# A change to a kernel

A Trainium2 kernel in raw Bass. Each change is traced through the code before it is run; then its result is given, and at the end why.

## The inputs

From the reference program:

~~~python
D_MODEL = 1024
BATCH = 1
SEQ = 512
DEPTH = 1
CTX_LEN = 256
GRID_W = 64
EPS = 1e-6
NEG_INF = -1e30
GDN_HEADS = 4
GDN_DK = 128
GDN_DV = 128
GDN_QKV = GDN_HEADS * (2 * GDN_DK + GDN_DV)
GDN_WIDTH = GDN_HEADS * GDN_DV
SHORT_CONV = 5
CHUNK = 64
ATT_HEADS = 8
ATT_KV_HEADS = 2
ATT_GROUP = ATT_HEADS // ATT_KV_HEADS
ATT_HD = 64
ATT_WIDTH = ATT_HEADS * ATT_HD
ATT_KV_WIDTH = ATT_KV_HEADS * ATT_HD
WINDOW = 128
ATT_BLOCK = 128
ROPE_BASE = 10000.0
AXIS_DIM = ATT_HD // 2
STATE_SIZES = (GDN_QKV, 2 * GDN_HEADS, 2 * GDN_HEADS, ATT_KV_WIDTH, ATT_KV_WIDTH)
REST_SIZES = (GDN_WIDTH, ATT_WIDTH, ATT_WIDTH, D_MODEL, D_MODEL)
N_STATE = GDN_QKV + 4 * GDN_HEADS + 2 * ATT_KV_WIDTH
N_IN = N_STATE + GDN_WIDTH + 2 * ATT_WIDTH + 2 * D_MODEL
DEPTH_2 = 2
PLE_DIM = 256
D_MIX = D_MODEL
MLA_HEADS = 8
MLA_NOPE = 64
MLA_ROPE = 32
MLA_V = 64
Q_LORA = 256
KV_LORA = 128
DIL_HEADS = 8
DIL_HEAD_DIM = 64
DIL_CONFIGS = ((128, 1), (512, 4), (2048, 16))
D_FF = 2816
NEG = -1e30
def setup_inputs(seed=0):
    out = dict(first_inputs(seed))
    for name, value in second_inputs(seed + 1).items():
        if name != "x":
            out[name + "_2"] = value
    return out
def setup_inputs(seed=0):
    import zlib
    import numpy as np
    out = dict(_drawn_inputs(seed))
    spreads = {}
    factors = {'ctx': 2.717,
     'norm_w': 8.0,
     'b_mod': 5.661,
     'a_log': 2.91,
     'gdn_norm_w': 26.702,
     'q_norm_w': 8.0,
     'k_norm_w': 8.0,
     'sink': 8.0,
     'q_norm_2': 58.76,
     'kv_norm_2': 29.912,
     'group_out_norm_2': 26.24,
     'norm_gains_2': 5.724}
    for name, (base, spread) in spreads.items():
        noise = np.random.default_rng([zlib.crc32(name.encode()), seed]).standard_normal(out[name].shape)
        drawn = base * np.exp(spread * noise) if base else spread * noise
        out[name] = jnp.asarray(drawn.astype(out[name].dtype))
    for name, factor in factors.items():
        out[name] = (out[name] * factor).astype(out[name].dtype)
    return out
~~~

## The kernel

This version passes the check below. Parts that the changes do not touch are left out, as marked.

~~~python
import itertools
import math
from contextlib import ExitStack, contextmanager
import concourse.bass as bass
import numpy as np
from concourse import mybir
F32 = mybir.dt.float32
F32R = mybir.dt.float32r
I32 = mybir.dt.int32
ALU = mybir.AluOpType
ACT = mybir.ActivationFunctionType
AX = mybir.AxisListType.X
# ... lines 13 to 20 left out
HEADS = 4
# ... lines 22 to 572 left out
def spread_columns(kit, pe, columns, blocks, bank=1):
# ... lines 574 to 579 left out
        self.kit, self.src, self.width, self.blocks, self.bank = kit, src, width, width // P, bank
# ... lines 581 to 615 left out
        self.kit, self.g0, self.parts, self.bank, self.rows, self.pair = kit, g0, parts, bank, rows, turned_pair
# ... lines 617 to 843 left out
def heads_and_gates(kit, h, raw, tokens, heads, tables, loads, gate_cols, g):
# ... lines 845 to 853 left out
    items = ([(ka[:, a:b], 2, gain_k) for a, b in halves] + [(q[:, t], 1, P ** -0.5) for t in range(HEADS)]
             + [(k[:, t, a:b], 1, 1.0) for t in range(HEADS) for a, b in halves] + [(qb[:, t], 2, gain_q) for t in range(4)])
    width = [src.shape[-1] for src, _, _ in items]
# ... lines 857 to 860 left out
    first_row = lambda i: (i - batches[batch(i)][0]) * items[i][1]
    SIDE = ["a0", "a1", "v0", "v1", "v2", "v3", "v4", "v5", "ka", "k0", "k1", "k2", "k3", "q0", "q1", "k4", "k5", "q2", "q3"]
    with ExitStack() as ctx:
# ... lines 864 to 869 left out
        with stage(kit) as (block, sem):
# ... lines 871 to 909 left out
            def _(pe):
# ... lines 911 to 950 left out
                def spread_item(i):
                    groups, b = items[i][1], batch(i)
# ... lines 953 to 1038 left out
            def _(act):
                def square_items(first, last):
                    for i in range(first, last):
                        if i >= 4:
                            act.wait_ge(summed, i - 3)
                        act.activation(squares[:, i % 4, 0:width[i]], items[i][0], ACT.Square).then_inc(squared, 1)
# ... lines 1045 to 1103 left out
            def _(dve):
# ... lines 1105 to 1116 left out
                def scale(i):
                    src, _, gain = items[i]
# ... lines 1119 to 1131 left out
                    else:
                        dve.wait_ge(cleared, 1)
                        dve.tensor_tensor(q_wide[0:HD, r - 1], by_cos[0:HD, r % 2], by_sin[0:HD, r % 2], ALU.add)
                        dve.tensor_tensor(q_wide[HD:P, r + 3], by_cos[HD:P, r % 2], by_sin[HD:P, r % 2],
                                          ALU.add).then_inc(rotated, 1)
                dve.memset(single[:, :], 0.0).then_inc(selected, 1)
                dve.memset(paired[:, :], 0.0).then_inc(selected, 1)
                dve.wait_ge(selected, 2)
                dve.memset(single[:, 11:12], 1.0).then_inc(selected, 1)
                dve.memset(paired[0:HD, 6:7], 1.0)
                dve.memset(paired[HD:P, 7:8], 1.0).then_inc(selected, 1)
                dve.wait_ge(turned, 1)
                dve.tensor_copy(va[:, 0:4].rearrange("p c n -> p (c n)"), side_bank("a0")).then_inc(side_read, 1)
                dve.wait_ge(turned, 2)
                dve.tensor_copy(va[:, 4:6].rearrange("p c n -> p (c n)"), side_bank("a1")[:, 0:256])
                dve.tensor_copy(gates[:, :, :].rearrange("p c n -> p (c n)"), side_bank("a1")[:, 256:352]).then_inc(side_read, 1)
                kit.w_make_lo(dve, g0)
                copy_v(0)
                copy_v(1)
                kit.w_make_lo(dve, g0 + 1)
                copy_v(2)
                copy_v(3)
                inverse(0)
                for t in range(1, TILES):
                    if t == 2:
                        scale(0)
                        scale(1)
                    if 3 <= t <= 5:
                        scale(4 * t - 10)
                        scale(4 * t - 9)
                    if t + 1 < TILES:
                        kit.w_make_lo(dve, g0 + t + 1)
                    if t == 1:
                        copy_v(4)
                        copy_v(5)
                    if t == 2:
                        inverse(1)
                        rotate(0)
                        dve.wait_ge(side_read, 2)
                        dve.tensor_tensor(by_chunk(a[:, :]), gates[:, :, 8:16], over_chunks(kit.par("dt_bias")),
                                          ALU.add).then_inc(shifted, 1)
                        dve.wait_ge(shifted, 1)
                        dve.scalar_tensor_tensor(mag[:, :], a[:, :], -1.0, a[:, :], ALU.mult, ALU.max).then_inc(mag_ready, 1)
                    if 3 <= t <= 5:
                        scale(4 * t - 8)
                        scale(4 * t - 7)
                    if t == 3:
                        dve.wait_ge(exp_ready, 1)
                        then(dve.tensor_scalar(u[:, :], e[:, :], 1.0, None, ALU.add))
                        then(dve.tensor_scalar(less[:, :], u[:, :], 1.0, None, ALU.subtract))
                        then(dve.tensor_scalar(zero[:, :], less[:, :], 0.0, None, ALU.is_equal))
                        then(dve.tensor_tensor(less[:, :], less[:, :], zero[:, :], ALU.add))
                        then(dve.reciprocal(u_inv[:, :], less[:, :]))
                    if t == 5:
                        inverse(2)
                        dve.wait_ge(ln_ready, 1)
                        then(dve.tensor_tensor(u_inv[:, :], ln_u[:, :], u_inv[:, :], ALU.mult))
                        then(dve.tensor_tensor(u_inv[:, :], u_inv[:, :], zero[:, :], ALU.add))
                        then(dve.tensor_tensor(u_inv[:, :], u_inv[:, :], e[:, :], ALU.mult))
                    if t == 6:
                        then(dve.scalar_tensor_tensor(pos[:, :], a[:, :], 0.0, u_inv[:, :], ALU.max, ALU.add))
                        dve.wait_ge(rate_ready, 1)
                        then(dve.tensor_tensor(by_chunk(decay[:, :]), by_chunk(pos[:, :]), over_chunks(rate[:, :]), ALU.mult))
                        for d in range(2):
                            dve.tensor_scalar(g[:, d], by_chunk(decay[:, :])[:, :, 4 * d:4 * d + 4], -1.0, FADED,
                                              ALU.mult, ALU.max).then_inc(g_ready, 1)
                        scale(14)
                        scale(15)
                scale(16)
                scale(17)
                for r in range(1, 5):
                    rotate(r)
                dve.wait_ge(g_summed, 1)
                dve.tensor_copy(flat(big_g), kit.banks[SUMS][:, 0:48]).then_inc(sums_copied, 1)
                dve.wait_ge(sums_copied, 1)
                dve.wait_ge(ends_ready, 1)
                dve.tensor_tensor(rest[:, :], kit.banks[0][:, 0:48], flat(big_g), ALU.subtract).then_inc(rest_ready, 1)
                dve.wait_ge(exp_g_ready, 1)
                dve.wait_ge(beta_ready, 2)
                dve.tensor_tensor(flat(beta_exp_g), flat(exp_g), flat(beta), ALU.mult)
# ... lines 1212 to 1218 stand in the diff
    turned_by = lambda f: done_by(min(per * f + per + 1, n - 1)) + 1
    with ExitStack() as ctx:
        sb = lambda m, s: ctx.enter_context(kit.nc.sbuf_tensor("window_" + m, s, F32))
        s_buf, p_buf, p_turned = sb("scores", [P, ahead, 1 + widest]), sb("probs", [P, ahead, 1 + widest]), sb(
            "probs_t", [P, 2, widest])
        peak, neg_peak, total, inv = sb("peak", [P, 4]), sb("neg_peak", [P, 4]), sb("total", [P, 4]), sb("inv", [P, 4])
        with stage(kit) as (block, sem):
            scored, masked, peaked, sunk = sem("scored"), sem("masked"), sem("peaked"), sem("sunk")
            exped, turned, copied, summed, inverted, stored = (sem("exped"), sem("turned"), sem("copied"),
                                                               sem("summed"), sem("inverted"), sem("stored"))
            out_bank = lambda job: kit.banks[6 + job % 2]
            @block.tensor
            def _(pe):
                def score(i):
                    if i >= ahead:
                        pe.wait_ge(masked, i - ahead + 1)
                    it = items[i]
                    for k, at in it["pieces"]:
                        last = pe.matmul(kit.pairs[i % 2][:, at:at + k.shape[-1]], it["q"], k, start=True, stop=True)
                    last.then_inc(scored, 1)
                def turn(i):
                    pe.wait_ge(exped, i + 1)
                    if i >= 1:
                        pe.wait_ge(copied, i)
                    for b in range(len(items[i]["values"])):
                        last = pe.transpose(kit.pairs[2][:, b * P:(b + 1) * P],
                                            p_buf[:, i % ahead, 1 + b * P:1 + (b + 1) * P], kit.square("ident"))
                    last.then_inc(turned, 1)
                def weigh(i):
                    job = done_by(i) - 1
                    pe.wait_ge(copied, i + 1)
                    if job >= 2:
                        pe.wait_ge(stored, job - 1)
                    v = items[i]["values"]
                    for b in range(len(v)):
                        last = pe.matmul(out_bank(job)[:, 0:HD], p_turned[:, i % 2, b * P:(b + 1) * P], v[b],
                                         start=(b == 0), stop=(b == len(v) - 1))
                    last.then_inc(summed, 1)
                def features(f):
                    job = turned_by(f) - 1
                    pe.wait_ge(stored, max(job - 1, done_by(per * f + per - 1)))
                    for b in range(4):
                        last = pe.transpose(out_bank(job)[:, b * P:(b + 1) * P], o_tok[:, b, f * P:(f + 1) * P],
                                            kit.square("ident"))
                    last.then_inc(summed, 1)
                for i in range(n + lag + 2):
                    if i < n:
                        score(i)
                    if lag <= i < n + lag:
                        turn(i - lag)
                    w = i - lag - 2
                    if w >= 0:
                        weigh(w)
                        if w % per == 1 and w > per:
                            features(w // per - 1)
                    if i >= n:
                        idle_products(kit, pe, 5, 2)
                features(3)
            @block.vector
            def _(dve):
                def mask(i):
                    it = items[i]
                    dve.wait_ge(scored, i + 1)
                    if i >= ahead:
                        dve.wait_ge(exped, i - ahead + 1)
                    w = it["width"]
                    dve.tensor_tensor_reduce(s_buf[:, i % ahead, 1:1 + w], kit.pairs[i % 2][:, 0:w], it["mask"], it["scale"],
                                             NEG, ALU.add, ALU.max, peak[:, i % 4:i % 4 + 1]).then_inc(masked, 1)
                    dve.wait_ge(masked, i + 1)
                    floor = kit.par("sink", it["head"], it["head"] + 1)
                    dve.tensor_scalar(neg_peak[:, i % 4:i % 4 + 1], peak[:, i % 4:i % 4 + 1], floor, -1.0, ALU.max,
                                      ALU.mult).then_inc(peaked, 1)
                def invert(i):
                    dve.wait_ge(exped, i + 1)
                    if i >= 4:
                        dve.wait_ge(stored, done_by(i - 4))
                    dve.reciprocal(inv[:, i % 4:i % 4 + 1], total[:, i % 4:i % 4 + 1]).then_inc(inverted, 1)
                def store(i):
                    job = done_by(i) - 1
                    dve.wait_ge(summed, job + 1)
                    dve.wait_ge(inverted, i + 1)
                    dve.tensor_scalar(items[i]["out"], out_bank(job)[:, 0:HD], inv[:, i % 4:i % 4 + 1], None,
                                      ALU.mult).then_inc(stored, 1)
                def gate(f):
                    job = turned_by(f) - 1
                    dve.wait_ge(summed, job + 1)
                    dve.tensor_tensor(dst[:, f], out_bank(job), times[:, f], ALU.mult).then_inc(stored, 1)
                for i in range(n + ahead + 2):
                    if i < n:
                        mask(i)
                    if ahead - 1 <= i < n + ahead - 1:
                        invert(i - ahead + 1)
                    w = i - ahead - 2
                    if w >= 0:
                        store(w)
                        if w % per == 1 and w > per:
                            gate(w // per - 1)
                gate(3)
            @block.gpsimd
            def _(pool):
                for i, it in enumerate(items):
                    if i >= ahead:
                        pool.wait_ge(exped, i - ahead + 1)
                    pool.tensor_copy(s_buf[:, i % ahead, 0:1], kit.par("sink", it["head"], it["head"] + 1)).then_inc(sunk, 1)
            @block.scalar
            def _(act):
                def exp(i):
                    act.wait_ge(peaked, i + 1)
                    act.wait_ge(sunk, i + 1)
                    if i >= ahead:
                        act.wait_ge(turned, i - ahead + 1)
                    if i >= 4:
                        act.wait_ge(inverted, i - 3)
                    w = items[i]["width"]
                    act.activation(p_buf[:, i % ahead, 0:1 + w], s_buf[:, i % ahead, 0:1 + w], ACT.Exp,
                                   bias=neg_peak[:, i % 4:i % 4 + 1],
                                   accum_out=total[:, i % 4:i % 4 + 1]).then_inc(exped, 1)
                def copy(i):
                    act.wait_ge(turned, i + 1)
                    if i >= 2:
                        act.wait_ge(summed, done_by(i - 2))
                    w = items[i]["width"]
                    act.activation(p_turned[:, i % 2, 0:w], kit.pairs[2][:, 0:w], ACT.Copy).then_inc(copied, 1)
                for i in range(n + ahead):
                    if i >= ahead:
                        copy(i - ahead)
                    if i < n:
                        exp(i)
def delta_inverse(kit, q, k, gate_cols, levels, inverse, attend, q_dec):
    beta, big_g = gate_cols[0], gate_cols[1]
    nc = kit.nc
    H, STEPS = 64, LEVELS - 1
    with ExitStack() as ctx:
        sb = lambda n, s: ctx.enter_context(nc.sbuf_tensor("inv_" + n, s, F32))
        low, near, x_mat = sb("low", [P, 2, 512]), sb("near", [P, 2, 512]), sb("x", [P, 2, 4 * H])
        a_mat, a_far, b_mat = sb("a", [P, 2, 2, 4 * H]), sb("a_far", [P, 2, 4 * H]), sb("b", [P, 2, 2, 4 * H])
        u_mat, t_mat, beta_far = sb("u", [P, 2, 2, 4 * H]), sb("t", [P, 2, 2, 4 * H]), sb("beta_far", [P, NCH, HEADS])
        heads = lambda x: x.rearrange("p (h n) -> p h n", h=HEADS)
        column = lambda x, width: x[:, :, None].to_broadcast([P, HEADS, width])
# ... lines 1358 to 1947 left out
def first_block(kit):
    nc = kit.nc
    dram = kit.dram
    with ExitStack() as outer:
# ... lines 1952 to 1955 left out
        with ExitStack() as state:
# ... lines 1957 to 1962 left out
            with ExitStack() as attn:
# ... lines 1964 to 1991 left out
                with ExitStack() as heads_ctx:
                    o_tok = heads_ctx.enter_context(nc.sbuf_tensor("o_tok", [P, 4, 512], F32))
                    items = []
                    for h in range(8):
                        lane = slice(HD * (h // 4), HD * (h // 4) + HD)
                        for n in range(4):
# ... lines 1998 to 2002 left out
                            items.append(dict(
# ... lines 2004 to 2006 left out
                    window_attention(kit, items, o_tok, zb, yb)
# ... lines 2008 to 2152 left out
class Mixer:
# ... lines 2154 to 2163 left out
    def __init__(self, kit, layer, delta_gain, leave, b):
# ... lines 2165 to 2191 left out
        self.items = [(kind, h, n) for kind in range(2) for h, n in order]
# ... lines 2193 to 2229 left out
    def item(self, i):
        kind, h, n = self.items[i]
# ... lines 2232 to 2269 left out
    def pe(self, pe):
# ... lines 2271 to 2323 left out
        def score(i):
            kind, head, _ = self.items[i]
# ... lines 2326 to 2369 left out
        def turn(i):
# ... lines 2371 to 2373 left out
            for c in range(self.items[i][2] + 1):
# ... lines 2375 to 2537 left out
    def dve(self, dve):
# ... lines 2539 to 2602 left out
        def mask(i):
            kind, _, n = self.items[i]
# ... lines 2605 to 2717 left out
class Ple:
# ... lines 2719 to 2721 left out
        self.kit, self.before, self.e0, self.emb, self.sig = kit, before, kit.take(3), emb, sig
# ... lines 2723 to 2870 left out
    def dve(self, dve):
# ... lines 2872 to 2874 left out
        entry.dve_tiles(dve, {s: lambda g=g: kit.w_make_lo(dve, g) for s, g in makes.items()}, KD - 1)
# ... lines 2876 to 3069 left out
def kernel(**inputs):
    import concourse.bacc as bacc
    from concourse.bass_utils import run_bass_kernel_spmd
    x = {name: np.asarray(value) for name, value in inputs.items()}
# ... lines 3074 to 3078 left out
    dram = {n: nc.dram_tensor(f"in_{n}", a.shape, mybir.dt.from_np(a.dtype), kind="ExternalInput").ap()
            for n, a in arrays.items()}
    dram["out"] = nc.dram_tensor("out_0", (P, KD, SEQ), F32, kind="ExternalOutput").ap()
    program(nc, dram)
    r = run_bass_kernel_spmd(nc, [{f"in_{n}": a for n, a in arrays.items()}], core_ids=[0])
    out = r.results[0]["out_0"]
    return np.ascontiguousarray(out.transpose(2, 1, 0).reshape(1, SEQ, D))
~~~

## The check

Each version is built for the chip and then run in the instruction-level simulator with its race detector on. The run must end, and the outputs must be finite and agree with the reference within bounds. A version can fail by a data race, a semaphore race, a deadlock, NaN or inf, wrong values, a read of memory that it has not written, or a refusal by the build. The simulator fills memory that was never written with NaN and refuses most reads of bytes that still belong to an earlier tile.

## Change 1, to the kernel above

~~~diff
--- before.py
+++ after.py
@@ -1212,7 +1212,7 @@
                 modulated.dve_biased(dve, mod, 2)
                 dve.tensor_copy(kit.gate[:, :], mod[:, 0, :, 0])
 def window_attention(kit, items, o_tok, times, dst):
-    n, ahead, lag = len(items), 2, 1
+    n, ahead, lag = len(items), 2, 2
     per = n // 4
     widest = max(it["width"] for it in items)
     done_by = lambda i: i + 1 + sum(i >= per * f + per + 2 for f in range(3))
~~~

### Trace

1. The diff has one hunk. `lag` goes from 1 to 2 and `ahead` stays 2. On the PE queue, `turn(i - lag)` and `weigh(i - lag - 2)` move one trip later relative to `score(i)`, and the loop `range(n + lag + 2)` gains a trip. The guard `if i >= n: idle_products(kit, pe, 5, 2)` keeps its start and runs four times instead of three. Buffers concerned: `kit.pairs[0..2]`, `p_buf`, `p_turned`, `out_bank`. The DVE, ACT and Pool loops do not name `lag`.

2. Sizes: 8 heads × 4 blocks give n = 32, per = 8. `done_by(i)` = i+1, plus one from i = 10, 18 and 26. New PE order: score0; score1; score2, turn0; score3, turn1; score4, turn2, weigh0; and so on. weigh31 falls at trip 35, the last of range(36), so no item is dropped.

3. Does the start deadlock? score2 needs masked 1, and mask0 needs only score0. turn0 needs exped 1. ACT issues exp0, exp1, copy0, exp2, copy1, exp3, copy2, exp4. copy0 needs turned 1, given at trip 2. exp2 needs peaked 3; mask2 needs scored 3 and exped 1, both available. copy2 needs turned 3 and summed `done_by(0)` = 1. Trip 4 issues score4 (masked 3), turn2 (exped 3, copied 2) and weigh0 (copied 1), so copy2 proceeds. The start runs through.

4. In a middle trip i, copy(i-2) needs turn(i-2) and weigh(i-4), both issued in PE trip i. turn(i-1) in the next trip needs that copy. DVE's `store(w)` with w = i-4 stands after mask(i) and invert(i-1). Those need score(i) and exp(i-1), and exp(i-1) needs turn(i-3). None of these needs store(i-4), so no cycle appears.

5. Features: at trip 13 the PE issues score13, turn11, weigh9, features(0). Its job is `done_by(9)` = 10 and it waits stored ≥ max(9, 8) = 9, given by store8 in DVE trip 12. gate(0) waits summed 11, given by features(0). weigh10 has job 11 and waits stored 10, given by store9; weigh11 waits stored 11, given by gate(0). copy12 waits `done_by(10)` = 12: eleven weighs plus one features. features(3) has job 35 and waits stored 35: 32 stores and 3 gates. The counts agree.

6. Slot reuse: score(i) waits for mask(i-2) before writing `pairs[i % 2]`. turn(i) waits copied i before `pairs[2]`. exp(i) waits turned i-1 before its `p_buf` slot. copy(i) waits for weigh(i-2) before its `p_turned` half. weigh waits stored job-1 for banks 6 and 7. All are explicit waits independent of `lag`.

7. The remaining PE writer is `idle_products`, which takes no visible semaphore. With lag 1, what preceded its first call at i = 32? turn(31), which waits exped 32 and copied 31. So mask(31) had finished reading `pairs[1]` and copy(30) had finished reading `pairs[2]`. With lag 2, trip 32 issues turn(30) and weigh(28), which wait only exped 31, copied 30, copied 29 and a stored count for an older job. Neither mask(31) nor copy(30) is ordered before the idle products any more.

8. Which bank do they hit? The body is left out, so whether 5 or 2 is the bank is not shown. If it is bank 2, and pairs are consecutive banks, that is the first half of `pairs[1]`, where mask(31) may still be reading score31. If it is bank 5, that is the second half of `pairs[2]`, which turn(30) has just written and copy(30) reads if item 30 is wider than 512. The use of pairs rather than single banks suggests widths above 512. If neither number is a bank, the products may land elsewhere and be harmless.

9. Would anything else order such a write? The Trainium skill's PSUM page says the hardware neither arbitrates nor stalls between a TensorE write and another engine's access to the same bank and quadrant; it raises a collision. PE queue order orders nothing against DVE or ACT. Only a wait would serve, and trip 32 has none for mask(31) or copy(30).

10. Weighing: counts, deadlock and slot waits hold. The lost order is between the first idle products at trip 32 and the last mask, or copy(30). Under either reading of the arguments as a bank this is an unordered PSUM write against a read. The forecast is a data race, with doubt left because the helper's body is unseen.

Verdict before the run: it fails with a data race (chance of passing: 32 in 100).

### Result

The version failed with a data race.

~~~text
PsumBankConflict: PSUM bank conflict (core 0): Activation READ(pair2) and the earlier PE WRITE(pair2) both use PSUM bank 5, partitions 0-31, and nothing orders them: the earlier instruction is PE instruction #1430 and engine Activation is only synchronized with PE instructions through #1428.
Prior Instruction I-2917 :  PE Matmult out=[dt.float32@pair2_set+512:[[1024, 128], [1, 256]]] in=[dt.float32@squares_set:[[1152, 128], [1, 256]], dt.float32@squares_set+128:[[1152, 128], [1, 128]]] start_tensor_calc=True stop_tensor_calc=True tile_size=(128, 128) tile_position=(0, 0) 
Current Instruction I-3621 : ACT Activation wait:S[set1_7]>=32 out=[dt.float32@window_probs_t_set:[[1280, 128], [1, 640]]] in=[dt.float32@pair2_set:[[1024, 128], [1, 640]], 0, 1, 0] func=ActivationFunctionType.Copy  update:S[set1_6]++1
~~~

## Trying a fix

Step 8's bank-5 reading, with step 7's lost order: `set1_7` is likely `summed`; 32 is `done_by(28)`, so the reader is copy(30), 640 columns wide. weigh(28) frees it; trip 32's idle products follow. They must start after turn(31) has waited for copied 31.

~~~diff
--- before.py
+++ after.py
@@ -1272,5 +1272,5 @@
                         if w % per == 1 and w > per:
                             features(w // per - 1)
-                    if i >= n:
+                    if i >= n + lag - 1:
                         idle_products(kit, pe, 5, 2)
                 features(3)
~~~

The idle products now begin in trip 33, behind turn(31), whose wait for copied 31 covers copy(30). They run three times, as before the change. copy(31) stays unordered against them, which is harmless only if item 31 is at most 512 wide; the same order passed with lag 1, so it likely is. Semaphore counts do not move. A second hidden fault is the remaining doubt, and a small one. Chance of passing: 91 in 100.

The patched version passed the check.

The pass confirms that starting the products behind turn(31) closes the reported conflict; the patched version was not run on a chip. The body of `idle_products` is left out, so that the reported matmul is one of its products rests on this pass, since only its guard differs. It cures the fault and keeps `lag` at 2. It gives up only the idle products of trip 32. The forecast's copy(31) is unordered against the calls of trips 33 and 34, but not of trip 35, since weigh(30) in trip 34 comes before the products and asks copied 31 and weigh(31) in trip 35 asks 32. Its width remains an inference.

## Why change 1 failed

The message and the Trainium skill's PSUM page give the rule: a TensorE write and another engine's access to one bank and quadrant need an order. Before the change the wait inside turn(31), ahead of the first idle call, supplied it. A run on a chip (none was made) could go wrong: the page reports collision errors and wrong reads, and a product landing first overwrites probabilities.

The trace in hindsight. The forecast was right, and step 7 decided it: it found the wait that the first idle call had under `lag` 1 and lost under `lag` 2. Step 8 rested on the left-out body of `idle_products` and on unprinted widths, and said so. The result bears out its bank 5 reading and a copy wider than 512. The other reading, bank 2 against mask(31), is not what the message names. In the patched version, as before the change, the first idle products do not wait for item 31's copy; that it stays within 512 columns is likely, since both versions pass.

To carry over. When a change delays one part of a software-pipelined loop, check each instruction without a wait of its own, such as a filler, whose guard does not move with it: it may have relied on a wait that used to come before it on the same queue.
